# A change to a kernel

A Trainium2 kernel in Tile. Each change is traced through the code before it is run; then its result is given, and at the end why.

## The inputs

From the reference program:

~~~python
D_MODEL = 2048
BATCH = 1
SEQ = 512
DEPTH = 1
CTX_LEN = 256
GRID_W = 64
N_DIR = 2
MIX_WIDTH = D_MODEL
GLA_HEADS = 4
GLA_WIDTH = MIX_WIDTH // 2
GLA_DV = GLA_WIDTH // GLA_HEADS
GLA_DK = GLA_DV // 2
GLA_LR = 16
GLA_NORMALIZER = 16.0
MLSTM_HEADS = 4
MLSTM_WIDTH = MIX_WIDTH - GLA_WIDTH
MLSTM_DV = MLSTM_WIDTH // MLSTM_HEADS
MLSTM_DK = MLSTM_DV // 2
CHUNK = 64
D_FF = 128 * ((8 * D_MODEL // 3 + 127) // 128)
CONV_K = 3
EPS = 1e-6
PROJ_SIZES = (GLA_HEADS * GLA_DK, GLA_HEADS * GLA_DK, GLA_WIDTH, GLA_WIDTH, GLA_LR,
              MLSTM_HEADS * MLSTM_DK, MLSTM_HEADS * MLSTM_DK, MLSTM_WIDTH, MLSTM_WIDTH,
              N_DIR * 2 * MLSTM_HEADS)
PROJ_WIDTH = sum(PROJ_SIZES)
PROJ_SPLITS = tuple(int(s) for s in np.cumsum(PROJ_SIZES)[:-1])
kernel_name = 'hymba_gla_mlstm_convffn_prefix_block'
_drawn_inputs = setup_inputs
def setup_inputs(seed: int = 0) -> dict:
    key = jax.random.key(seed)
    ks = jax.random.split(key, 20)
    f32 = jnp.float32
    L = DEPTH
    def nrm(k, shape, s):
        return jax.random.normal(k, shape, f32) * s
    gate_base = jnp.array([0.0, 3.0], f32)[None, None, :, None]
    return {
        'x': nrm(ks[0], (BATCH, SEQ, D_MODEL), 1.0),
        'c': nrm(ks[1], (BATCH, D_MODEL), 1.0),
        'ctx': nrm(ks[2], (BATCH, CTX_LEN, D_MODEL), 1.0),
        'c_ctx': nrm(ks[3], (D_MODEL,), 1.0),
        'w_mod': nrm(ks[4], (L, D_MODEL, 6 * D_MODEL), D_MODEL ** -0.5),
        'b_mod': nrm(ks[5], (L, 6 * D_MODEL), 0.01),
        'g_norm1': 1.0 + nrm(ks[6], (L, D_MODEL), 0.05),
        'g_norm2': 1.0 + nrm(ks[7], (L, D_MODEL), 0.05),
        'w_in': nrm(ks[8], (L, D_MODEL, PROJ_WIDTH), D_MODEL ** -0.5),
        'gla_w_lr': nrm(ks[9], (L, N_DIR, GLA_LR, GLA_HEADS * GLA_DK), GLA_LR ** -0.5),
        'gla_b_lr': nrm(ks[10], (L, N_DIR, GLA_HEADS * GLA_DK), 0.1),
        'mlstm_b_gate': gate_base + nrm(ks[11], (L, N_DIR, 2, MLSTM_HEADS), 0.1),
        'gla_g_norm': 1.0 + nrm(ks[12], (L, GLA_DV), 0.05),
        'mlstm_g_norm': 1.0 + nrm(ks[13], (L, MLSTM_DV), 0.05),
        'w_out': nrm(ks[14], (L, MIX_WIDTH, D_MODEL), MIX_WIDTH ** -0.5),
        'w_up': nrm(ks[15], (L, D_MODEL, 2 * D_FF), D_MODEL ** -0.5),
        'conv_w': nrm(ks[16], (L, CONV_K, CONV_K, D_FF), 1.0 / CONV_K),
        'conv_b': nrm(ks[17], (L, D_FF), 0.01),
        'w_down': nrm(ks[18], (L, D_FF, D_MODEL), D_FF ** -0.5),
        'g_final': 1.0 + nrm(ks[19], (D_MODEL,), 0.05),
    }
def setup_inputs(seed=0):
    import zlib
    import numpy as np
    out = dict(_drawn_inputs(seed))
    spreads = {}
    factors = {'b_mod': 2.802,
     'gla_b_lr': 2.848,
     'gla_g_norm': 3.113,
     'mlstm_g_norm': 4.485,
     'conv_b': 21.515}
    for name, (base, spread) in spreads.items():
        noise = np.random.default_rng([zlib.crc32(name.encode()), seed]).standard_normal(out[name].shape)
        drawn = base * np.exp(spread * noise) if base else spread * noise
        out[name] = __import__('jax').numpy.asarray(drawn.astype(out[name].dtype))
    for name, factor in factors.items():
        out[name] = (out[name] * factor).astype(out[name].dtype)
    return out
~~~

## The kernel

This version passes the check below. Parts that the changes do not touch are left out, as marked.

~~~python
from contextlib import ExitStack
import numpy as np
import concourse.bacc as bacc
import concourse.bass as bass
import concourse.tile as tile
from concourse import mybir
from concourse._compat import with_exitstack
from concourse.bass_utils import run_bass_kernel_spmd
F32 = mybir.dt.float32
F32R = mybir.dt.float32r
BF16 = mybir.dt.bfloat16
U8 = mybir.dt.uint8
AF = mybir.ActivationFunctionType
ALU = mybir.AluOpType
PSUM = bass.MemoryType.PSUM
P = 128
HW = 256
D = 2048
KT = D // P
KP = KT // 2
T = 512
TJ = T // P
TC = 256
CJ = TC // P
H = 4
DK = 128
DV = 256
ROWS, GW = 8, 64
FF = 5504
NF = FF // P
EPS = 1e-6
SCALE = DK ** -0.5
DECAY = 1.0 / 16.0
LEVELS = [1, 2, 4, 8, 16, 32, 64]
QUADS = [3] + [4] * 10
NQ = len(QUADS)
GLA_COLS = {"q": 0, "k": 512, "v": 1024, "g": 2048, "lr": 3072}
ML_COLS = {"q": 3088, "k": 3600, "v": 4112, "g": 5136, "lr": 6160}
C_LS, C_US, C_SEG = (P * i for i in range(3))
C_SA = C_SEG + T
C_ID = C_SA + 96
C_ONE = C_ID + P
C_LO = C_ONE + 1
C_END = C_LO + 64
def constants():
    c = np.zeros((P, C_END), np.float32)
    i = np.arange(P)
    c[:, C_ID : C_ID + P] = np.eye(P)
    c[:, C_LS : C_LS + P] = i[:, None] > i[None, :]
    c[:, C_US : C_US + P] = i[:, None] < i[None, :]
    c[:, C_SEG : C_SEG + T] = np.arange(T) % P > 0
    c[:, C_SA : C_SA + 96] = i[:, None] % 32 == np.arange(96)[None, :] % 32
    c[:, C_ONE] = 1.0
    c[64:96, C_LO] = -1.0
    c[32:64, C_LO + 1] = c[97, C_LO + 1] = -1.0
    return c
def picks():
    c = np.zeros((96, P), np.float32)
    for t in range(2):
        for d in range(2):
            for r in range(4):
                c[[16 + 8 * d + 4 * t + r, 80 + 8 * d + 4 * t + r], 36 * t + 32 * d + r] = 1.0
    c[0:36, 72:108] = np.eye(36)
    return c
def masks():
    m = np.zeros((P, len(LEVELS), P), np.float32)
    a, z = np.arange(P)[:, None], np.arange(P)[None, :]
    for n, b in enumerate(LEVELS):
        m[:, n, :] = (a // (2 * b) == z // (2 * b)) & (a // b != z // b)
    return m
@with_exitstack
def block_kernel(ctx: ExitStack, tc: tile.TileContext, a: dict, out: bass.AP):
    nc = tc.nc
    V, S, G, PE = nc.vector, nc.scalar, nc.gpsimd, nc.tensor
    def pool(stack, name, bufs=1, space=None, waits="pool"):
        if space is None:
            return stack.enter_context(tc.tile_pool(name=name, bufs=bufs, reuse_waits=waits))
        return stack.enter_context(tc.tile_pool(name=name, bufs=bufs, space=space, reuse_waits=waits))
    def sub(o, x, y):
        V.tensor_tensor(out=o, in0=x, in1=y, op=ALU.subtract)
    def mul(o, x, y):
        return V.tensor_tensor(out=o, in0=x, in1=y, op=ALU.mult).ins
    def add(o, x, y):
        V.tensor_tensor(out=o, in0=x, in1=y, op=ALU.add)
    cast = [None]
    def split(hi, lo, x):
        cast[0] = S.copy(hi, x).ins
        return V.tensor_tensor(out=lo, in0=x, in1=hi.bitcast(F32), op=ALU.subtract).ins
    pinned = [False]
    def mm(*args, **kw):
        ins = PE.matmul(*args, **kw)
        if pinned[0]:
            tc.keep_in_program_order(ins)
    def tr(*args):
        ins = PE.transpose(*args)
        if pinned[0]:
            tc.keep_in_program_order(ins)
    def mm3(o, ah, al, bh, bl, start, stop, **kw):
        mm(o, ah, bh, start=start, stop=False, **kw)
        mm(o, ah, bl, start=False, stop=False, **kw)
        mm(o, al, bh, start=False, stop=stop, **kw)
    keep = pool(ctx, "keep")
    cst = keep.tile([P, C_END], F32, name="cst")
    cols = keep.tile([P, 148], F32, name="cols")
    msk = keep.tile([P, len(LEVELS), P], U8, name="msk")
    mtot = keep.tile([P, 128], F32, name="mtot")
    few = keep.tile([P, 128], F32, name="few")
    eps, gate_shift = few[:, 0:1], few[:, 4:7]
    modc = {n: keep.tile([P, KT], F32, name=f"mod{n}") for n in (2, 3, 4, 5)}
    V.memset(eps, EPS)
    yp = pool(ctx, "yp")
    st_a = ExitStack()
    wraw = pool(st_a, "wraw", 4)
    mod_raw = []
    mods_done = set()
    mod_turn = [0]
    crow = [None]
    whi = pool(st_a, "whi", 2)
    wlo = pool(st_a, "wlo", 2)
    actp = pool(st_a, "actp")
    st_p = ExitStack()
    psA = pool(st_p, "psA", 6, PSUM)
    psB = pool(st_p, "psB", 2, PSUM)
    wts = [wraw, whi, wlo]
    banks8 = []
    def cc(off, n=P, p=P):
        return cst[0:p, off : off + n]
    ident = cc(C_ID)
    ones = cst[:, C_ONE : C_ONE + 1].to_broadcast([P, P])
    gn1, gn2, gnf, gnh = cols[:, 0:16], cols[:, 16:32], cols[:, 128:144], cols[:, 144:148]
    bmod = cols[:, 32:128]
    def acc(name, shape=(P, T)):
        return (banks8[0] if banks8 else psA).tile(list(shape), F32, name=name, tag="acc")
    def psb(name, shape=(P, T)):
        return banks8[0].tile(list(shape), F32, name=name, tag="acc") if banks8 else \
            psB.tile(list(shape), F32, name=name, tag="psb")
    def ytile(k, name, shape=(P, T), dtype=F32):
        return yp.tile(list(shape), dtype, name=name, tag=f"y{k}")
    def acttile(k, part, name):
        return actp.tile([P, T], F32R, name=name, tag=f"a{part}{k}")
    last_rsqrt = [None, None]
    def mean_rsqrt(s, n, v, t, o):
        S.activation(t, s, AF.Ln, scale=1.0 / n, bias=eps[0 : s.shape[0], :])
        V.tensor_scalar(out=v, in0=s, scalar1=1.0 / n, scalar2=EPS, op0=ALU.mult, op1=ALU.add)
        last_rsqrt[0] = S.activation(o, t, AF.Exp, scale=-0.5).ins
        V.scalar_tensor_tensor(out=t, in0=o, scalar=-0.5, in1=o, op0=ALU.mult, op1=ALU.mult)
        mul(t, t, v)
        last_rsqrt[1] = V.scalar_tensor_tensor(out=o, in0=t, scalar=1.5, in1=o, op0=ALU.add, op1=ALU.mult).ins
# ... lines 149 to 151 left out
    def fill():
        credit[0] += rate[0]
        while credit[0] >= 1:
            credit[0] -= 1
            if fillers:
                fillers.pop(0)()
    def load_raw(src, name, n=2, w=512):
        raw = wts[0].tile([P, n, w], F32, name=f"raw_{name}", tag="raw")
        nc.sync.dma_start(raw, src)
        return raw
    def split_new(x, name, shape, at=1):
        hi = wts[at].tile([P, *shape], F32R, name=f"hi_{name}", tag=f"hi{at}")
        lo = wts[at + 1].tile([P, *shape], F32R, name=f"lo_{name}", tag=f"lo{at}")
        parted[0] = split(hi, lo, x)
        return hi, lo
    def load_split(src, name, n=2, w=512, queue=()):
        raw = load_raw(src, name, n, w)
        with tc.high_priority(), behind(queue):
            parts = split_new(raw, name, (n, w))
        fill()
        return parts
    def behind(queue):
        stack = ExitStack()
        for ins in queue:
            stack.enter_context(tc.issue_after(ins))
        return stack
    def load_sums(src, name, queue=()):
        x = load_raw(src, name).rearrange("p a (b c) -> p (a b) c", c=HW)
        s = wts[5].tile([P, 4, HW], F32, name=f"sum_{name}", tag="sum")
        with tc.high_priority(), behind(queue):
            plain = split_new(x[:, 0:3, :], f"a{name}", (3, HW), 3)
            add(s[:, 0:2, :], x[:, 0:3:2, :], x[:, 3:4, :].to_broadcast([P, 2, HW]))
            add(s[:, 2, :], s[:, 1, :], x[:, 0, :])
            add(s[:, 3, :], s[:, 2, :], x[:, 1, :])
            sums = split_new(s, f"b{name}", (4, HW))
        return plain, sums
    def unit_steps(src, name, xh, xl, accs, kps=range(KP), queue={}):
        n = len(accs)
        for kp in kps:
            wh, wl = load_split(src[kp], f"{name}_{kp}", w=P * n, queue=queue.get(kp, ()))
            for i in range(n):
                for kk in range(2):
                    k = 2 * kp + kk
                    mm3(accs[i], wh[:, kk, P * i : P * i + P], wl[:, kk, P * i : P * i + P],
                        xh[k], xl[k], k == 2 * kps[0], k == 2 * kps[-1] + 1)
                yield 1.36
    def unit(src, name, xh, xl, n=4):
        accs = [acc(f"{name}_{i}") for i in range(n)]
        for _ in unit_steps(src, name, xh, xl, accs):
            pass
        return accs
    def weave(stages, steps):
        debt = 0.0
        for need in stages:
            debt += need
            while debt > 0:
                took = next(steps, None)
                if took is None:
                    debt = 0.0
                    break
                debt -= took
    def mod_load(region, n):
        raws = []
        for q in range(4):
            raws.append((wraw if q == 3 else mraw).tile([P, 4, 256], F32, name=f"raw_m{region}_{n}_{q}", tag="raw"))
            nc.sync.dma_start(raws[q], a["w_mod1"][region, n, q])
        return raws
    def mod_rows(region, n, raws):
        bank = psb(f"ps_m{region}_{n}")
        ps = bank[:, 0:256]
        for q in range(4):
            for g in range(4):
                mm(ps[32 * g : 32 * g + 32, :], cact[:, 4 * q + g, :], raws[q][:, g, :],
                   start=(q == 0), stop=(q == 3), skip_group_check=True)
        rows = tmp.tile([P, 256], F32, name=f"rows_m{region}_{n}", tag="rows")
        with tc.high_priority():
            S.copy(rows, ps)
        return bank, rows
    def mod_cols(region, n, bank, rows):
        pt = bank[:, 256:512].rearrange("p (b c) -> p b c", b=2)
        for b in range(2):
            tr(pt[:, b, :], rows[:, P * b : P * b + P], ident)
        ks = slice(2 * n, 2 * n + 2)
        o = (scol if region == 1 else shcol)[:, ks, :]
        with tc.high_priority():
            V.tensor_reduce(out=o, in_=pt.rearrange("p b (g c) -> p b c g", g=4)[:, :, 0:2, :], axis=mybir.AxisListType.X,
                            op=ALU.add)
            finish_cols(region, n)
    def finish_cols(region, n):
        ks = slice(2 * n, 2 * n + 2)
        o = (scol if region == 1 else shcol)[:, ks, :]
        if region == 1:
            for k in (2 * n, 2 * n + 1):
                V.tensor_scalar(out=scol[:, k, :], in0=scol[:, k, :], scalar1=bp1[:, k : k + 1],
                                scalar2=gn1[:, k : k + 1], op0=ALU.add, op1=ALU.mult)
        else:
            add(o, o, bmod[:, ks].unsqueeze(2).to_broadcast([P, 2, 2]))
    def mod_tile(name):
        if mod_raw:
            return mod_raw[-1].tile([P, 2, T], F32, name=name, tag="raw")
        mod_turn[0] ^= 1
        return wtile(name, ("sc", "qi")[mod_turn[0]], 2, T)
    def mod_chunk(region, k, i):
        name = f"m{region}_{k}_{i}"
        raw = mod_tile(f"raw_{name}")
        nc.sync.dma_start(raw, a["w_mod2"][i, region - 2, k])
        x = raw.rearrange("p a b -> p (a b)")
        at = 2 * (KT * (region - 2) + k) + i
        with tc.issue_after(parted[0]):
            V.scalar_tensor_tensor(out=x, in0=x, scalar=1.0, in1=crow[0], op0=ALU.mult, op1=ALU.mult,
                                   accum_out=mtot[:, at : at + 1])
    def mod_end(region):
        mods_done.add(region)
        o = modc[region]
        m = mtot[:, 2 * KT * (region - 2) : 2 * KT * (region - 1)].rearrange("p (k i) -> p k i", i=2)
        add(o, m[:, :, 0], m[:, :, 1])
        add(o, o, bmod[:, 16 * region : 16 * region + 16])
        if region == 4:
            V.scalar_tensor_tensor(out=o, in0=o, scalar=1.0, in1=gn2, op0=ALU.add, op1=ALU.mult)
    def spread(o, at):
        nc.gpsimd.dma_start(o, bass.AP(crow_d.tensor, crow_d.offset + KP * P * at, [[0, P], [1, KP * P]]))
    def mod_row(i):
        crow[0] = accp.tile([P, KP * P], F32, name=f"crow{i}", tag="sums")
        spread(crow[0], i)
    both_rows = [None]
    def last_rows(i):
        both_rows[0] = hcp.tile([P, 2, KP * P], F32, name=f"rows{i}", tag="hc67")
        for n in range(2):
            spread(both_rows[0][:, n, :], 2 * n + i)
    def last_load(i, r):
        raws = []
        for n in range(2):
            raws.append(mraw.tile([P, KP * P], F32, name=f"raw_n{i}{r}{n}", tag="raw"))
            nc.sync.dma_start(raws[n], a["w_mod0"][i, r, n])
        return raws
    def last_sums(i, r, raws, step):
        n, c = step // 2, step % 2
        at = 8 * r + 4 * n + 2 * c + i
        o = raws[n] if c else tmp.tile([P, KP * P], BF16, name=f"none{i}{r}{n}", tag="sq")
        V.scalar_tensor_tensor(out=o, in0=raws[n], scalar=1.0, in1=both_rows[0][:, c, :], op0=ALU.mult,
                               op1=ALU.mult, accum_out=mtot[:, at : at + 1])
    def last_end():
        ks = slice(KT - 2, KT)
        m = mtot[:, 0:16].rearrange("p (r n c i) -> p r n c i", r=2, n=2, c=2)
        for r, o in enumerate((shcol, scol)):
            add(o[:, ks, :], m[:, r, :, :, 0], m[:, r, :, :, 1])
        finish_cols(0, KP - 1)
        finish_cols(1, KP - 1)
    def mod_fillers(regions):
        fillers.append(lambda: mod_row(0))
        for i in range(2):
            for region in regions:
                fillers.extend(lambda r=region, k=k, i=i: mod_chunk(r, k, i) for k in range(KT))
                if i:
                    fillers.append(lambda r=region: mod_end(r))
            if i == 0:
                fillers.extend([lambda: mod_row(1)] + [lambda: None] * 4)
    def project_chunk(kp, wh, wl, o, g, first=0, last=KT - 1):
# ... lines 310 to 324 left out
    BANKS = [(P, T)] * 2 + [(P, 2, DV)] * 2 + [(P, DK + DV)] * 2
    def project_steps(h, banks):
        for kp in range(KP):
            rate[0] = 1.25 if h > H else 0
            wh, wl = load_split(a["w_heads"][h, kp], f"h{h}_{kp}")
            for g in range(6):
                project_chunk(kp, wh, wl, banks[g], g)
                yield (1.36, 1.36, 1.44, 1.44, 1.04, 1.04)[g]
    def early_group(kp, g, w, sums):
# ... lines 334 to 336 left out
        if g < 4 and kp in (0, EARLY):
            pl, tag = (actp, f"ah{KT - 4 + g}") if kp == 0 else (yp, f"y{4 + g}")
            o = sums[g] = pl.tile(list(BANKS[g]), F32, name=f"e{kp}_{g}", tag=tag)
        scale = SCALE if g == 0 else 1.0
# ... lines 341 to 345 left out
    def early_pair(w, sums):
        (wh, wl), ps = w, [psb(f"a1_0_{g}", BANKS[g]) for g in range(2)]
        for n, (ws, xs) in enumerate(((wh, hx[0]), (wl, hx[0]), (wh, hx[1]))):
            for k in range(2):
                for g in range(2):
                    mm(ps[g], ws[:, k, P * g : P * g + P], xs[k], start=(n == 0 and k == 0), stop=(n == 2 and k == 1))
        for g in range(2):
            sums[g] = actp.tile(list(BANKS[g]), F32, name=f"e0_{g}", tag=f"ah{KT - 4 + g}")
            with tc.high_priority():
                S.activation(sums[g], ps[g], AF.Copy, scale=SCALE if g == 0 else 1.0)
    early_both = []
    def silu_rows():
        cr = [tmp.tile([2 * KT, P], F32, name=f"cr{i}", tag="rows") for i in range(2)]
        nc.sync.dma_start(cr[0], a["c_row"])
        S.activation(cr[1], cr[0], AF.Exp, scale=-1.0)
        V.tensor_scalar(out=cr[1], in0=cr[1], scalar1=1.0, scalar2=None, op0=ALU.add)
        V.reciprocal(out=cr[1], in_=cr[1])
        mul(cr[1], cr[0], cr[1])
        nc.gpsimd.dma_start(crow_d, cr[1])
    def project_first():
        banks = [acc(f"a0_{g}", BANKS[g]) for g in range(6)]
        both = accp.tile([P, CJ, T], F32, name="e0_c", tag="sums")
# ... lines 368 to 412 left out
        def last_step(kp, half, g):
            what = turns.get((kp, half))
            if what and g < 4:
                last_sums(*what, lasts[what], g)
            if what == (1, 0) and g == 4:
                last_end()
        for kp in range(1, KP):
# ... lines 420 to 452 left out
                        raws[0] = mod_load(0, kp + 2)
                    if (kp, 1) in loads:
                        lasts[loads[kp, 1]] = last_load(*loads[kp, 1])
                if g == 3 and kp + 2 < KP - 1:
                    mod_cols(1, kp + 2, *rows)
        return banks, sums
    st_h = ExitStack()
    states = pool(st_h, "states")
    glr = states.tile([98, T + TC], F32R, name="glr")
    acol = states.tile([P, 2, CJ + TJ, H], F32, name="acol")
    thr = states.tile([P, 2, TJ, H], F32, name="thr")
    gcol = states.tile([P, 2, TJ, H], F32, name="gcol")
    wc = states.tile([P, 2, CJ + 2 * TJ - 2, H], F32, name="wc")
    pick = states.tile([96, 128], F32R, name="pick")
    negg = [states.tile([36, T], F32R, name=f"neg{p}") for p in "hl"]
    bg = states.tile([36, 24], F32, name="bg")[:, 0:2]
    accp = pool(st_h, "accp")
    dram = ctx.enter_context(tc.tile_pool(name="dram", bufs=1, space=bass.MemoryType.DRAM))
    crow_d = dram.tile([2 * KT, P], F32, name="crow_d", tag="crow")
    st_hc = ExitStack()
    hcp = pool(st_hc, "hcp")
    hx = ([], [])
    hc = ([], [])
    late_hc = []
    EARLY = 4
    st_0 = ExitStack()
    xp = pool(st_0, "xp")
    tmp = pool(st_0, "tmp0", 2)
    mraw = pool(st_0, "mraw", 7)
    wsm = xp.tile([P, KT, 32], F32, name="wsm")
    cact = xp.tile([P, KT, 32], F32, name="cact")
    cv = xp.tile([P, 32], F32, name="cv")
    ce = xp.tile([P, 32], F32, name="ce")
    bp1 = xp.tile([P, KT], F32, name="bp1")
    scol = xp.tile([P, KT, 2], F32, name="scol")
    shcol = xp.tile([P, KT, 2], F32, name="shcol")
    rstd = xp.tile([P, T + TC], F32, name="rstd")
    nc.sync.dma_start(cv, a["cvec"])
    xl = [ytile(k, f"xl{k}") for k in range(KT)]
    xcp = [actp.tile([P, 2, TC], F32, name=f"xc{j}", tag=f"al{KT // 2 + j}") for j in range(KT // 2)]
    xc = [xcp[k // 2][:, k % 2, :] for k in range(KT)]
    for k in range(KT):
        nc.sync.dma_start(xl[k], a["xT"][k])
    nc.sync.dma_start(cst[:, C_ID : C_LO + 2], a["consts"][:, C_ID : C_LO + 2])
    nc.sync.dma_start(cols, a["cols"])
    S.preload_act_table_set("natural_log_exp_and_others")
    S.activation(ce, cv, AF.Exp, scale=-1.0)
    V.tensor_scalar(out=ce, in0=ce, scalar1=1.0, scalar2=None, op0=ALU.add)
    V.reciprocal(out=ce, in_=ce)
    V.memset(cact, 0.0)
    mul(cact[:, :, 0], cv[:, 0:16], ce[:, 0:16])
    mul(cact[:, :, 1], cv[:, 16:32], ce[:, 16:32])
    V.tensor_scalar(out=bp1, in0=bmod[:, 16:32], scalar1=1.0, scalar2=None, op0=ALU.add)
    def stream_rstd(xs, o, name, n):
        tot = xp.tile([P, T], F32, name=f"sq_{name}", tag="sqs")
        for k, x in enumerate(xs):
            if k == 0:
                sq = tot
            elif len(xs) == KT:
                tag = f"ah{1 + k}" if k < 11 else f"al{k - 9}"
                sq = actp.tile([P, T], F32, name=f"sq_{name}{k}", tag=tag)
            else:
                sq = tmp.tile([P, T], F32, name=f"sq_{name}{k}", tag="sq")
# ... lines 516 to 521 left out
        var = tmp.tile([P, n], F32, name=f"var_{name}", tag="sq")
        scr = tmp.tile([P, n], F32, name=f"scr_{name}", tag="sq")
        mean_rsqrt(ps, D, var, scr, o)
    rl, rc = rstd[:, 0:T], rstd[:, T:]
    def modulate(n, streams):
        def part(x, r, k, c, hi, lo):
            S.activation(hi, x, AF.Identity, bias=shcol[:, k, c : c + 1])
            return V.scalar_tensor_tensor(out=lo, in0=x, scalar=shcol[:, k, c : c + 1], in1=hi.bitcast(F32), op0=ALU.add,
                                          op1=ALU.subtract).ins
        ks = (2 * n, 2 * n + 1)
        for k in ks:
            if "x" in streams:
                V.scalar_tensor_tensor(out=xl[k], in0=xl[k], scalar=scol[:, k, 0:1], in1=rl, op0=ALU.mult, op1=ALU.mult)
            if "c" in streams:
                V.scalar_tensor_tensor(out=xc[k], in0=xc[k], scalar=scol[:, k, 1:2], in1=rc, op0=ALU.mult, op1=ALU.mult)
        for k in ks:
            if "x" in streams:
                hx[0].append(acttile(k, "h", f"hTh{k}"))
                hx[1].append(acttile(k, "l", f"hTl{k}"))
                ins = part(xl[k], rl, k, 0, hx[0][k], hx[1][k])
            if "c" in streams:
                if k < 12:
                    hc[0].append(hcp.tile([P, TC], F32R, name=f"hch{k}"))
                    hc[1].append(hcp.tile([P, TC], F32R, name=f"hcl{k}"))
                else:
                    if k == 12:
                        late_hc.append(hcp.tile([P, 8, TC], F32R, name="hc67", tag="hc67"))
                    for i in range(2):
                        hc[i].append(late_hc[0][:, 2 * (k - 12) + i, :])
                ins = part(xc[k], rc, k, 1, hc[0][k], hc[1][k])
        return ins
    def shifted(n):
        for k in (2 * n, 2 * n + 1):
            if not 4 <= k < 8:
                S.activation(xl[k], xl[k], AF.Identity, bias=shcol[:, k, 0:1])
# ... lines 557 to 561 left out
    nc.sync.dma_start(early_w, a["w_lr"][0])
    nc.sync.dma_start(bg, a["b_gate"])
    mskf = mraw.tile([P, len(LEVELS), P], F32, name="mskf", tag="raw")
    nc.sync.dma_start(mskf, a["masks"])
# ... lines 566 to 568 left out
    pickf = mraw.tile([96, 128], F32, name="pickf", tag="raw")
# ... lines 570 to 572 left out
    def small_rows(i):
        c0, n = ((0, T), (T, TC))[i]
        ps = psb(f"glr{c0}", (96, n))
        mm(ps, cc(C_SA, 96), gm[i], start=True, stop=True)
        o = glr[0:96, c0 : c0 + n]
        with tc.high_priority():
            S.copy(o, ps)
            V.scalar_tensor_tensor(out=o, in0=o.bitcast(F32), scalar=cc(C_LO, 1, 96), in1=ps, op0=ALU.mult, op1=ALU.add)
    def split_rows(wlr, raw):
        S.copy(wlr, raw)
        V.scalar_tensor_tensor(out=wlr, in0=wlr.bitcast(F32), scalar=cc(C_LO + 1, 1, 98), in1=raw,
                               op0=ALU.mult, op1=ALU.add)
    early_wlr = ytile(14, "wlr0", (P, 2, DK), F32R)[0:98]
    pinned[0] = True
    for c0, n, hs, m in ((0, T, hx, gm[0]), (T, TC, hc, gm[1])):
        ps = psb(f"gm{c0}", (P, n))
        for k in range(KT):
            g = 32 * (k % 4)
            parts = [h[k].bitcast(F32) for h in hs]
            if hs is hx and not 4 <= k < 8:
                parts = [xl[k]]
            for i, part in enumerate(parts):
                mm(ps[g : g + 32, :], wsm[:, k, :], part, start=(k < 4 and i == 0),
                   stop=(k >= 12 and i == len(parts) - 1), skip_group_check=True)
            if c0 and k == 3:
                with tc.high_priority():
# ... lines 599 to 608 left out
    def wtile(name, tag, *shape):
        return (wkh if tag in ("qk", "v", "kn", "vn") else wk).tile([P, *shape], F32, name=name, tag=tag)
# ... lines 611 to 630 left out
    def log_sigmoid(o, ps, t):
        S.activation(t, ps, AF.Abs)
        S.activation(t, t, AF.Exp, scale=-1.0)
        S.activation(t, t, AF.Ln, bias=1.0)
        V.scalar_tensor_tensor(out=o, in0=ps, scalar=0.0, in1=t, op0=ALU.min, op1=ALU.subtract)
# ... lines 636 to 651 left out
    def gla_prep(h, out):
        wlr = early_wlr
        if h:
            raw = wtile(f"wlraw{h}", "wlraw", 2, DK)[0:98]
            nc.sync.dma_start(raw, a["w_lr"][h])
            wlr = wk.tile([98, 2, DK], F32R, name=f"wlr{h}", tag="wlr")
# ... lines 658 to 704 left out
    def crossed(ex, b, fwd):
        n = T // (2 * b)
        at, step = (b, T - b) if fwd else (0, T + b)
        return bass.AP(ex.tensor, ex.offset + at, [ex.ap[0], [2 * b, n], [step, 2], [1, b]])
    def level_decays(h, lv, bt):
        b = LEVELS[lv]
        n = T // (2 * b)
        ex = wk2.tile([P, 2, T], F32, name=f"ex{h}_{lv}", tag="ex")
# ... lines 713 to 721 left out
    def gla_ahead(h, prep):
        prep["ex"] = [level_decays(h, lv, prep["bt"]) for lv in range(2)]
    def gla(h, pair, qk, v, kn, vn, yT, prep, fill, after, pending, first=iter(())):
# ... lines 725 to 819 left out
    def ml_gates(end):
        W = T + TC
# ... lines 822 to 826 left out
        li = wk2.tile([36, W], F32, name="li", tag="ex")
        pf = wk2.tile([36, W], F32, name="pf", tag="ex")
        ab = wk.tile([36, W], F32, name="ab", tag="tmp")
        cum = wk.tile([36, W], F32, name="cum", tag="la")
# ... lines 831 to 858 left out
        dg = wk.tile([36, TJ, H], F32, name="dg", tag="st1")
# ... lines 860 to 890 left out
    def mlstm(h, _, qk, v, kn, vn, yT):
# ... lines 892 to 901 left out
        for d in range(2):
# ... lines 903 to 907 left out
            ed = wk2.tile([P, 10 * P + 6], F32, name=f"ed{h}{d}", tag="ex")
# ... lines 909 to 943 left out
        for n in range(TJ - 1):
            for d, i in ((0, n), (1, 2 - n)):
                ps = psb(f"st{h}{d}{n}", (P, DV + 2))
                mm(ps, ktt[d][:, i, :], v[i + d], start=True, stop=True)
                V.scalar_tensor_tensor(out=st[d][n + 1], in0=st[d][n], scalar=wc[:, d, CJ + 3 + n, hh : hh + 1],
                                       in1=ps, op0=ALU.mult, op1=ALU.add)
            yield 1.4
# ... lines 951 to 953 left out
        for j in range(TJ):
            for d in range(2):
# ... lines 956 to 959 left out
                dn = wtile(f"dn{h}_{j}{d}", f"dn{d}", 1)
                V.tensor_scalar(out=dn, in0=po[:, DV : DV + 1], scalar1=-1.0, scalar2=thr[:, d, j, hh : hh + 1],
                                op0=ALU.mult, op1=ALU.max)
                V.tensor_tensor(out=dn, in0=po[:, DV : DV + 1], in1=dn, op=ALU.max)
# ... lines 964 to 998 left out
    def stages(h, tiles):
        yield 2.7
        if h >= H:
            yield from mlstm(h, *tiles, yT)
        elif h + 1 < H:
            end = yield from gla(h, *tiles, yT, preps[h], (4.1, 2), gla_prep(h + 1, preps[h + 1]), ends.pop())
            gla_ahead(h + 1, preps[h + 1])
            ends.append(end)
        else:
            end = yield from gla(h, *tiles, yT, preps[h], (2.7, 1.3), iter(()), ends.pop())
            yield from ml_gates(end)
# ... lines 1010 to 1026 left out
    st_3 = ExitStack()
    gp = pool(st_3, "gp", 2)
    rp = pool(st_3, "rp")
    mod_raw.append(pool(st_3, "mraw3", 4, waits="tile"))
    rate[0] = 1.75
    for g in range(4):
        if g:
            accs = unit(a["w_gates"][g], f"ga{g}", *hx)
        for i in range(4):
            k = 4 * g + i
            sg = gp.tile([P, T], F32, name=f"sg{k}", tag="sg")
            with tc.high_priority():
                S.activation(sg, accs[i], AF.Silu if g < 2 else AF.Sigmoid)
                mul(yT[k], yT[k], sg)
    tc.keep_in_program_order(S.preload_act_table_set("natural_log_exp_and_others"))
    yh, yl, x2 = [], [], []
# ... lines 1043 to 1047 left out
    def residual(k, ps, gate, sl=slice(0, T)):
        xx = x2[k][:, sl]
        last_residual[0] = V.scalar_tensor_tensor(out=xx, in0=ps, scalar=gate[:, k : k + 1], in1=xx, op0=ALU.mult,
                                                  op1=ALU.add).ins
    last_square = [None]
    def square(k, sums, pl, tag, sl=slice(0, T), apart=True):
        n = sl.stop - sl.start
        first = not sums
        sq = pl.tile([P, n], F32, name=f"sq{tag}{k}", tag=f"{tag}s" if first else f"{tag}{k}" if k >= KT - 2 else tag)
        last_square[0] = S.activation(sq, x2[k][:, sl], AF.Square).ins
        if first or (k >= KT - 2 and apart):
            sums.append(sq)
        else:
            add(sums[0], sums[0], sq)
    def idle_products(o, x, n):
        for _ in range(n):
            mm(o, ones, x, start=True, stop=True)
    def token_rstd(sums, pl, name, n=T, idle=0):
        nj = n // P
        ps = psb(f"ps_{name}", (P, nj))
        for i, sq in enumerate(sums):
            for j in range(nj):
                mm(ps[:, j : j + 1], sq[:, P * j : P * j + P], cst[:, C_ONE : C_ONE + 1],
                   start=(i == 0 and j == 0), stop=(i == len(sums) - 1), skip_group_check=True)
        var, scr, r = (pl.tile([P, nj], F32, name=f"{t}_{name}", tag=t) for t in ("rs1", "rs2", "rs3"))
        with tc.high_priority():
# ... lines 1074 to 1080 left out
    x2d = [dram.tile([P, T], F32, name=f"x2d{k}", tag=f"x{k}") for k in range(KT)]
    sums2 = []
    st_r = ExitStack()
    bare, pre = (st_r.enter_context(tc.tile_pool(name=n, bufs=1, side="right")) for n in ("bare", "pre"))
    bh, bl, gate_w = [], [], {}
    def gate_raw(kp):
        return load_raw(a["w_up3"][0][kp], f"ug0_{kp}", w=384)
    def gate_ahead(kp):
        gate_w[kp] = [pre.tile([P, 2, 384], F32R, name=f"g{p}_{kp}", tag=f"{p}{kp}") for p in "hl"]
        split(*gate_w[kp], gate_raw(kp))
    def bare_tile(k):
        sk = modc[4][:, k : k + 1]
        for part, name in ((bh, "h"), (bl, "l")):
            part.append(bare.tile([P, T], F32R, name=f"b{name}{k}", tag=f"{name}{k}"))
        S.activation(bh[k], x2[k], AF.Copy, scale=sk)
        V.scalar_tensor_tensor(out=bl[k], in0=x2[k], scalar=sk, in1=bh[k].bitcast(F32), op0=ALU.mult, op1=ALU.subtract)
    def gate_product(i, kp, kk, xh, xl, start=False, stop=False):
        wh, wl = (w[:, kk, P * i : P * i + P] for w in gate_w[kp])
        mm3(gate_accs[i], wh, wl, xh, xl, start, stop, skip_group_check=True)
# ... lines 1100 to 1108 left out
        accs = unit(a["w_out"][n], f"wo{n}", yh, yl)
        for k in range(4 * n, 4 * n + 4):
            x2.append(ytile(k, f"x2_{k}"))
            nc.sync.dma_start(x2[k], a["xT"][k])
        with tc.high_priority():
            for i in range(4):
                residual(4 * n + i, accs[i], modc[2])
                nc.gpsimd.dma_start(x2d[4 * n + i], x2[4 * n + i])
                square(4 * n + i, sums2, rp, "sq", apart=False)
    shift_w = bare.tile([P, 384], F32, name="shift_w")
    for kp in range(2):
        raw = gate_raw(kp)
        with tc.high_priority():
            gate_w[kp] = split_new(raw, f"ug0_{kp}", (2, 384))
        for kk in range(2):
            k = 2 * kp + kk
            bk = modc[3][:, k : k + 1]
            if k == 0:
                V.tensor_scalar(out=shift_w, in0=raw[:, kk, :], scalar1=bk, scalar2=None, op0=ALU.mult)
            else:
                V.scalar_tensor_tensor(out=shift_w, in0=raw[:, kk, :], scalar=bk, in1=shift_w, op0=ALU.mult, op1=ALU.add)
    gate_accs = [acc(f"ug0_{i}") for i in range(3)]
    root = token_rstd(sums2, rp, "rms2")
# ... lines 1132 to 1138 left out
    for i in range(3):
        mm(ps[:, i : i + 1], shift_w[:, P * i : P * i + P], cst[:, C_ONE : C_ONE + 1], start=(i == 0), stop=(i == 2),
           skip_group_check=True)
    S.copy(gate_shift, ps)
    with tc.high_priority():
        r2 = next(root)
        r2s = bare.tile([P, T], F32, name="r2s", tag="h0")
# ... lines 1146 to 1148 left out
            gate_product(i, 1, kk, bh[2 + kk], bl[2 + kk], stop=kk == 1)
    pinned[0] = False
    assert not fillers
    st_3.close()
    st_h.close()
    st_a.close()
    wts[:] = [pool(ctx, n, b, waits="tile")
              for n, b in (("mraw", 4), ("mhi", 2), ("mlo", 2), ("ahi", 2), ("alo", 2), ("msum", 2))]
    bp = {"q": pool(ctx, "bq", waits="tile")}
    fp = pool(ctx, "fp", waits="tile")
    def operand(j, part, what, name, shape, dtype=F32R):
        return bp[what].tile(list(shape), dtype, name=name, tag=f"b{part}{what}{j}")
    def flat(x):
        return x.rearrange("p a b -> p (a b)")
    bq = [[operand(j, part, "q", f"bq{part}{j}", (P, 4, HW)) for j in range(KP)] for part in "hl"]
    h2 = [[flat(b[k // 2][:, 2 * (k % 2) : 2 * (k % 2) + 2, :]) for k in range(KT)] for b in bq]
    normed = {}
    def kept(bi):
        tc.keep_in_program_order(bi)
    def weigh(k):
        return V.scalar_tensor_tensor(out=x2[k], in0=x2[k], scalar=modc[4][:, k : k + 1], in1=r2, op0=ALU.mult, op1=ALU.mult)
    def upper(k):
        return S.activation(h2[0][k], x2[k], AF.Identity, bias=modc[3][:, k : k + 1])
    def lower(k):
        return V.scalar_tensor_tensor(out=h2[1][k], in0=x2[k], scalar=modc[3][:, k : k + 1], in1=h2[0][k].bitcast(F32),
                                      op0=ALU.add, op1=ALU.subtract)
    def settle(i):
        return V.tensor_tensor(out=gate_accs[i], in0=gate_accs[i], in1=r2s, op=ALU.mult)
# ... lines 1177 to 1187 left out
    def half(k, i):
        return x2[k][:, HW * i : HW * i + HW]
    def rest(j):
        return half(4 * (j // 2) + 2, j % 2)
    def token_sums(j):
        k0, k1 = 2 * j, 2 * j + 1
        for k in (k0, k1):
            S.activation(x2[k], x2[k], AF.Identity, bias=modc[3][:, k : k + 1])
        sub(half(k0, 0), half(k0, 1), half(k0, 0))
        sub(half(k0, 1), half(k0, 1), half(k1, 1))
        sub(half(k1, 1), half(k1, 1), half(k0, 0))
        split(flat(bt[0][j][:, 0:2, :]), flat(bt[1][j][:, 0:2, :]), x2[k0])
        sub(rest(j), half(k1, 1), half(k1, 0))
        split(bt[0][j][:, 2, :], bt[1][j][:, 2, :], half(k1, 1))
    def token_last(j):
        split(bq[0][j][:, 1, :], bq[1][j][:, 1, :], rest(j))
    cwt = fp.tile([P, NF, 9], F32, name="cwt")
    cbt = fp.tile([P, 152], F32, name="cbt")[:, 0:NF]
    nc.sync.dma_start(cwt, a["conv_w"])
    nc.sync.dma_start(cbt, a["conv_b"])
    pads = fp.tile([P, 4, ROWS + 2, GW + 2], F32, name="pads")
    G.memset(pads, 0.0)
    gs = {}
    def seven(src, name, queue=()):
        ps = [acc(f"{name}_{n}", (P, 2, HW)) for n in range(7)]
        for kp in range(KP):
            w = load_sums(src[kp], f"{name}_{kp}", queue if kp < 3 else ())
            for o, (g, s, b, c) in zip(ps, PRODUCTS):
                for m in range(2):
                    ms = slice(P * m, P * m + P)
                    mm3(o[:, m, :], w[g][0][:, s, ms], w[g][1][:, s, ms], b[0][kp][:, c, :], b[1][kp][:, c, :],
                        kp == 0 and m == 0, kp == KP - 1, skip_group_check=True)
        return ps
    def four(ps, name, put):
        p1, p2, p4, p6, p7, p5, p3 = ps
        u, v = ytile(9, f"u_{name}", (P, 2, HW)), ytile(11, f"v_{name}", (P, 2, HW))
        with tc.high_priority():
            S.copy(u, p1)
            put(0, 0, u, p2, ALU.add)
            sub(u, u, p6)
            sub(v, p7, u)
            put(1, 0, v, p4, ALU.subtract)
            put(1, 1, v, p5, ALU.add)
            sub(u, u, p5)
            put(0, 1, u, p3, ALU.add)
    def first_f(q):
        return 4 * q - 1 if q else 0
    def up_gate(q):
        if q == 0:
            for kp in range(2, KP):
                if kp not in gate_w:
                    gate_w[kp] = load_split(a["w_up3"][0][kp], f"ug0_{kp}", w=384, queue=normed[9])
                for i in range(3) if kp < KP - 1 else reversed(range(3)):
                    for kk in range(2):
                        k = 2 * kp + kk
                        gate_product(i, kp, kk, h2[0][k], h2[1][k], stop=k == KT - 1)
            with tc.high_priority():
                for i, ps in enumerate(gate_accs):
                    S.activation(pads[:, i, 1 : ROWS + 1, 1 : GW + 1], ps.rearrange("p (r c) -> p r c", c=GW), AF.Identity,
                                 bias=gate_shift[:, i : i + 1])
        else:
            def put(mh, th, x, ps, op):
                V.tensor_tensor(out=pads[:, 2 * mh : 2 * mh + 2, 1 + 4 * th : 5 + 4 * th, 1 : GW + 1],
                                in0=x.rearrange("p m (r c) -> p m r c", c=GW),
                                in1=ps.rearrange("p m (r c) -> p m r c", c=GW), op=op)
            four(seven(a["w_up4"][2 * q - 2], f"ug{q}"), f"ug{q}", put)
    def convolve(q):
        convs = []
        for i in range(QUADS[q]):
            f = first_f(q) + i
            t = ytile((8, 12, 13)[i] if q == 0 else 8 + 2 * i, f"cv{f}")
            t3 = t.rearrange("p (r c) -> p r c", c=GW)
            for tap in range(9):
                src = pads[:, i, tap // 3 : tap // 3 + ROWS, tap % 3 : tap % 3 + GW]
                w = cwt[:, f, tap : tap + 1]
                if tap == 0:
                    S.activation(t3, src, AF.Identity, scale=w, bias=cbt[:, f : f + 1])
                else:
                    V.scalar_tensor_tensor(out=t3, in0=src, scalar=w, in1=t3, op0=ALU.mult, op1=ALU.add)
# ... lines 1267 to 1269 left out
    def product(q, convs, i):
        if q == 0:
            gh, gl = (ytile((4, 5, 7, 15, 2, 6)[2 * i + n], f"g{p}{i}", dtype=F32R) for n, p in enumerate("hl"))
        elif q == NQ - 1:
            gh, gl = (operand(4 + i, p, "t", f"g{p}{first_f(q) + i}", (P, T)) for p in "hl")
        else:
            gh, gl = (ytile(2 * i + n, f"g{p}{first_f(q) + i}", dtype=F32R) for n, p in enumerate("hl"))
        split(gh, gl, convs[i])
        gs[first_f(q) + i] = (gh, gl)
    def up_val(q, convs, queue):
        def put(mh, th, x, ps, op):
            t = ytile(13, f"t{q}_{mh}{th}", (P, 2, HW))
            V.tensor_tensor(out=t, in0=x, in1=ps, op=op)
            for i in range(2):
                c = convs[2 * mh + i][:, HW * th : HW * th + HW]
                mul(c, c, t[:, i, :])
            if (mh, th) in ((1, 1), (0, 1)):
                for i in range(2):
                    product(q, convs, 2 * mh + i)
        four(seven(a["w_up4"][2 * q - 1], f"uv{q}", queue), f"uv{q}", put)
    def down_block(q, blk, by_f=False):
        accs = [acc(f"dn{q}_{blk}_{i}") for i in range(4)]
        fs = list(range(first_f(q), first_f(q) + QUADS[q]))
        for p in range(0, len(fs), 2):
            pair = fs[p : p + 2]
            wh, wl = load_split(a["w_down"][blk][:, pair[0] : pair[0] + len(pair), :], f"d{pair[0]}_{blk}", n=len(pair))
            order = [(i, ff) for i in range(4) for ff in range(len(pair))]
            if by_f:
                order = [(i, ff) for ff in range(len(pair)) for i in range(4)]
            for i, ff in order:
                f = pair[ff]
# ... lines 1301 to 1303 left out
    def down_sums(q, blks, by_f=False):
        for blk in blks:
            accs = down_block(q, blk, by_f and blk == blks[0])
            with tc.high_priority():
                for i in range(4):
                    k = 4 * blk + i
                    name = f"st{q}_{k}"
                    t = ytile(15 if q else 0, name) if i == 3 else stp.tile([P, T], F32, name=name, tag="st")
                    S.activation(t, accs[i], AF.Copy, scale=modc[5][:, k : k + 1])
                    nc.gpsimd.dma_start(x2d[k], t, accum_op=ALU.add)
    up_gate(0)
    st_r.close()
    bp["t"] = pool(ctx, "bt", waits="tile")
    stp = pool(ctx, "stp", 3, waits="tile")
    bt = [[operand(j, part, "t", f"bt{part}{j}", (P, 3, HW)) for j in range(KP)] for part in "hl"]
    PRODUCTS = ((0, 0, bq, 0), (0, 1, bq, 2), (0, 2, bq, 1), (1, 2, bt, 2), (1, 0, bt, 1), (1, 1, bt, 0), (1, 3, bq, 3))
    st_p.close()
    banks8.append(pool(ctx, "psM", 8, PSUM, waits="tile"))
    for j in reversed(range(KP)):
        token_sums(j)
    vals = []
    accs = [acc(f"uv0_{i}") for i in range(3)][::-1]
    for _ in unit_steps(a["w_up3"][1], "uv0", *h2, accs, [*range(2, KP), 0, 1], {2: normed[15], 3: normed[3]}):
# ... lines 1327 to 1344 left out
    q = NQ - 1
    fs = list(range(first_f(q), NF))
    xf = [operand(j, "h", "q", f"xf{j}", (P, 2, T), F32) for j in range(KP)]
    x2 = [xf[k // 2][:, k % 2, :] for k in range(KT)]
# ... lines 1349 to 1351 left out
    class Late:
        at = {}
        def tile(self, shape, dtype, name, tag):
            n = self.at.setdefault(tag, len(self.at))
            return ytile((n + 8) % 16, name, shape, dtype)
    sqp = Late()
    sums3 = [[], []]
# ... lines 1359 to 1371 left out
    for n, f in enumerate(fs):
        raw = wts[0].tile([P, T], F32, name=f"raw_dl{f}", tag="raw")
        wh, wl = (operand(n, part, "t", f"dl{part}{f}", (P, T)) for part in "hl")
        nc.sync.dma_start(raw, a["w_down"][3][:, f, :])
        with tc.high_priority():
            split(wh, wl, raw)
        wd.append((wh, wl))
    def out_tile(hf, j):
        shape, name = [P, 2, T // 2], f"o{hf}_{2 * j}"
        if hf == 0:
            return operand(j, "l", "q", name, shape, F32)
        pl, tag = (wts[0], "raw") if j < 4 else (wts[1], "hi1") if j < 6 else (wts[2], "lo1")
        return pl.tile(shape, F32, name=name, tag=tag)
    def scaled(hf, r3):
        sl = halves[hf]
        r3s = sqp.tile([P, T // 2], F32, name=f"r3s{hf}", tag=f"r3s{hf}")
# ... lines 1388 to 1414 left out
    for hf, sl in enumerate(halves):
        accs = [acc(f"dl{hf}_{i}", (P, T // 2)) for i in range(4)]
        order = [(n, i) for n in range(len(fs)) for i in range(4)]
        if hf == 1:
            order = [(n, i) for i in range(4) for n in range(len(fs))]
        for at, (n, i) in enumerate(order):
            if hf and at in (4, 8):
# ... lines 1422 to 1427 left out
            mm3(accs[i], wd[n][0][:, P * i : P * i + P], wd[n][1][:, P * i : P * i + P],
                gh[:, sl], gl[:, sl], n == 0, n == len(fs) - 1)
        with tc.high_priority():
            for i in range(4):
# ... lines 1432 to 1444 left out
def arrange(x, c, ctx, c_ctx, w_mod, b_mod, g_norm1, g_norm2, w_in, gla_w_lr, gla_b_lr, mlstm_b_gate,
            gla_g_norm, mlstm_g_norm, w_out, w_up, conv_w, conv_b, w_down, g_final):
    def col(v):
        return v.reshape(-1, P).T
    def blocks(w, n):
        return w.reshape(-1, 2, P, n).transpose(0, 2, 1, 3)
# ... lines 1451 to 1479 left out
    r["w_lr"] = lr.reshape(2, 98, H, DK).transpose(2, 1, 0, 3)
    bg = np.zeros((36, 2), np.float32)
    for d in range(2):
        bg[32 * d : 32 * d + H] = mlstm_b_gate[0, d].T
    r["b_gate"] = bg
    r["w_out"] = np.stack([blocks(w_out[:, 512 * n : 512 * n + 512], 512) for n in range(4)])
    up = np.stack([blocks(w_up[:, FF * s + 384 + 512 * q : FF * s + 896 + 512 * q], 512)
# ... lines 1487 to 1493 left out
def build(nc, arrays):
    ins = {k: nc.dram_tensor(f"in_{k}", v.shape, mybir.dt.from_np(v.dtype), kind="ExternalInput").ap()
           for k, v in arrays.items()}
    out = nc.dram_tensor("out_0", (2, KP, P, 2, T // 2), F32, kind="ExternalOutput").ap()
    with tile.TileContext(nc) as tc:
        block_kernel(tc, ins, out)
def kernel(**inputs):
    arrays = arrange(**{k: np.asarray(v) for k, v in inputs.items()})
    nc = bacc.Bacc("TRN2", target_bir_lowering=False, num_devices=1, dynamic_dma_scratch_size=1024)
    build(nc, arrays)
    r = run_bass_kernel_spmd(nc, [{f"in_{k}": v for k, v in arrays.items()}], core_ids=[0])
    return r.results[0]["out_0"].transpose(0, 4, 1, 3, 2).reshape(1, T, D)
~~~

## The check

Each version is built for the chip and then run in the instruction-level simulator with its race detector on. The run must end, and the outputs must be finite and agree with the reference within bounds. A version can fail by a data race, a semaphore race, a deadlock, NaN or inf, wrong values, a read of memory that it has not written, or a refusal by the build. The simulator fills memory that was never written with NaN and refuses most reads of bytes that still belong to an earlier tile. Tile gives a tile its slot at its first write; tiles of one tag take their slots in the order in which the code first writes them, while other ready work may be reordered; a deadlock over slots is found when the kernel is built.

## Change 1, to the kernel above

~~~diff
--- before.py
+++ after.py
@@ -99,6 +99,9 @@
         mm(o, ah, bh, start=start, stop=False, **kw)
         mm(o, ah, bl, start=False, stop=False, **kw)
         mm(o, al, bh, start=False, stop=stop, **kw)
+    def slots(pl, sizes):
+        for tag, n in sizes:
+            pl.tile([P, n], F32, name=f"slot_{tag}", tag=tag)
     keep = pool(ctx, "keep")
     cst = keep.tile([P, C_END], F32, name="cst")
     cols = keep.tile([P, 148], F32, name="cols")
@@ -109,6 +112,7 @@
     modc = {n: keep.tile([P, KT], F32, name=f"mod{n}") for n in (2, 3, 4, 5)}
     V.memset(eps, EPS)
     yp = pool(ctx, "yp")
+    slots(yp, [("pad", 8)] + [(f"y{k}", T + {3: 16, 15: 104}.get(k, 0)) for k in range(KT)])
     st_a = ExitStack()
     wraw = pool(st_a, "wraw", 4)
     mod_raw = []
@@ -118,6 +122,7 @@
     whi = pool(st_a, "whi", 2)
     wlo = pool(st_a, "wlo", 2)
     actp = pool(st_a, "actp")
+    slots(actp, [(f"a{p}{k}", T + (16 if (p, k % 2) == ("l", 1) else 0)) for kp in range(KP) for p in "hl" for k in (2 * kp, 2 * kp + 1)])
     st_p = ExitStack()
     psA = pool(st_p, "psA", 6, PSUM)
     psB = pool(st_p, "psB", 2, PSUM)
@@ -1155,6 +1160,7 @@
     wts[:] = [pool(ctx, n, b, waits="tile")
               for n, b in (("mraw", 4), ("mhi", 2), ("mlo", 2), ("ahi", 2), ("alo", 2), ("msum", 2))]
     bp = {"q": pool(ctx, "bq", waits="tile")}
+    slots(bp["q"], [(f"b{part}q{j}", 2 * T + 16) for part in "hl" for j in range(KP)])
     fp = pool(ctx, "fp", waits="tile")
     def operand(j, part, what, name, shape, dtype=F32R):
         return bp[what].tile(list(shape), dtype, name=name, tag=f"b{part}{what}{j}")
@@ -1314,6 +1320,7 @@
     up_gate(0)
     st_r.close()
     bp["t"] = pool(ctx, "bt", waits="tile")
+    slots(bp["t"], [("pad", 24)] + [(f"b{part}t{j}", 3 * HW + 16) for part in "hl" for j in range(KP)])
     stp = pool(ctx, "stp", 3, waits="tile")
     bt = [[operand(j, part, "t", f"bt{part}{j}", (P, 3, HW)) for j in range(KP)] for part in "hl"]
     PRODUCTS = ((0, 0, bq, 0), (0, 1, bq, 2), (0, 2, bq, 1), (1, 2, bt, 2), (1, 0, bt, 1), (1, 1, bt, 0), (1, 3, bq, 3))
~~~

### Trace

1. Hunks, in order.
 - A helper `slots(pl, sizes)` calls `pl.tile([P, n], F32, ...)` per tag and issues no instruction.
 - `yp`: tag `pad` (8 floats) and `y0`..`y15` at 512 floats, with `y3` at 528 and `y15` at 616.
 - `actp`: tags `ah0`..`al15` at 512 floats, odd `al` at 528.
 - `bq`: 16 tags at 1040 floats.
 - `bt`: tag `pad` (24 floats) and 16 tags at 784 floats.
 - No semaphore, PSUM bank or index changes.

2. Do the new names meet the old tags? `ytile` uses `f"y{k}"` and `acttile` uses `f"a{part}{k}"`. `operand` uses `f"b{part}{what}{j}"`, so `bhq0` and `blt7`. The slot lists spell `y0`, `ah0`, `bhq0` and `bht0`. They match, so each call only raises a tag's maximum size.

3. Can an unwritten tile hold the single slot of its tag and block the real one? A tile takes its slot at its first write. `slot_y0` has no write and no reader, so `xl[0]`, the first written `y0` tile, finds the slot free. The same holds for `slot_bhq0` ahead of `bq` and `slot_bht0` ahead of `bt`. No deadlock follows.

4. Could a real tile read the padding? `bq` tiles remain `(P, 4, HW)`, 1024 of 1040 floats. `bt` tiles remain `(P, 3, HW)`, 768 of 784. `xl[15]` remains 512 of 616. Views such as `flat(b[k // 2][:, ...])` come from the tile's own shape. No access reaches the pad bytes, so neither NaN nor a stale read arises.

5. Operand legality: starts move by multiples of 32 bytes, so 4-byte element alignment stays. Partitions are untouched.

6. Does the space still suffice? Growth per partition:
 - `yp`: 32 + 64 + 416 = 512.
 - `actp`: 8 × 64 = 512.
 - `bq`: 16 × 64 = 1024.
 - `bt`: 96 + 16 × 64 = 1120.

 The last phase holds `keep`, `yp`, six weight pools, `bq`, `fp`, `bt` and `stp`.
 - `keep`: `cst` 1057 floats, 4228 padded to 4256; `cols` 608; `msk` 896; `mtot` 512; `few` 512; `modc` 256. Sum 7040.
 - `yp`: 32768 + 512 = 33280.
 - weights: `mraw` 4 × 4096, `mhi` and `mlo` 2 × 4096 each, `ahi` and `alo` 2 × 3072 each, `msum` 2 × 4096. Sum 53248.
 - `bq`: 16 × 4160 = 66560.
 - `fp`: `cwt` 1568, `cbt` 608, `pads` 10560. Sum 12736.
 - `bt`: 96 + 16 × 3136 = 50272.
 - `stp`: 3 × 2048 = 6144.

 Total 229280. Before the change it was 226624.

7. What is the limit? The Trainium skill's SBUF page gives 224 KiB active per partition, 229376 bytes, less the DMA-descriptor scratch. `kernel` sets `dynamic_dma_scratch_size=1024`. If that is bytes per partition, as the default 16 KiB carveout is, 228352 bytes remain. The old last phase leaves 1728. The new one exceeds it by 928.

8. Is the first phase a second case? Printed tiles:
 - `keep` 7040, `yp` 33280.
 - `wraw` 16384, `whi` 8192, `wlo` 8192, `actp` 66048.
 - `states` 8608: `glr` 3072, `acol` 192, `thr` 128, `gcol` 128, `wc` 384, `pick` 512, `negg` 4096, `bg` 96.
 - `accp` 4096, `hcp` 24576 + 8192.
 - `xp` 9792: `wsm` 2048, `cact` 2048, `cv` and `ce` 256, `bp1` 64, `scol` and `shcol` 256, `rstd` 3072, `sqs` 2048.
 - `tmp` 2 × (2048 + 1024) = 6144, `mraw` 28672.

 The sum is 229216, against 228192 before. The old sum fits 228352 with 160 bytes spare; the new one is over by 864. Parts of `project_first` and `stream_rstd` are left out and could only add to this.

9. Could the `bare` and `pre` phase matter? `keep`, `yp`, weights, `bq` and `fp` come to 172864, leaving 55488 under 228352. The number of `gate_ahead` calls is left out, so no total forms. It adds nothing to the finding.

10. What remains uncertain: both new totals lie under the full 229376, by 96 and 160 bytes. If the scratch did not come out of the same partition bytes, both might fit, and if a never-written tile did not enlarge its tag, everything would fit. The tag rule sizes slots to the largest of all tiles with the tag, which counts the unwritten ones.

11. Weighing: slot order, operand bounds and alignment all close. The one fault found is space. The two phases added up in steps 6 and 8 pass the limit left after the 1024-byte scratch, on every schedule and at build time. The forecast is a refusal by the build for lack of SBUF, with real doubt about how the scratch is counted.

Verdict before the run: the build refuses it (chance of passing: 42 in 100).

### Result

The version was refused by the build.

~~~text
ValueError: Not enough space for pool "mraw" with 28 kb per partition, max_allocated=0 in MemoryType.SB. There was 27.125 kb per partition left
  Pool allocated at kernel.py:77
  line 1510, in kernel: build(nc, arrays)
  line 1506, in build: block_kernel(tc, ins, out)
~~~

## Trying a fix

Step 8 found it: `mraw` needs 28672 bytes, 27776 remain, 896 short; the 1024 added bytes met a spare of 128. Step 7's last phase also overflows. Shortening unused tails of `cst`, `few`, `cbt` and `y15` frees both while every padded slot stays.

~~~diff
--- before.py
+++ after.py
@@ -42,5 +42,5 @@
 C_ONE = C_ID + P
 C_LO = C_ONE + 1
-C_END = C_LO + 64
+C_END = C_LO + 2
 def constants():
     c = np.zeros((P, C_END), np.float32)
@@ -108,10 +108,10 @@
     msk = keep.tile([P, len(LEVELS), P], U8, name="msk")
     mtot = keep.tile([P, 128], F32, name="mtot")
-    few = keep.tile([P, 128], F32, name="few")
+    few = keep.tile([P, 8], F32, name="few")
     eps, gate_shift = few[:, 0:1], few[:, 4:7]
     modc = {n: keep.tile([P, KT], F32, name=f"mod{n}") for n in (2, 3, 4, 5)}
     V.memset(eps, EPS)
     yp = pool(ctx, "yp")
-    slots(yp, [("pad", 8)] + [(f"y{k}", T + {3: 16, 15: 104}.get(k, 0)) for k in range(KT)])
+    slots(yp, [("pad", 8)] + [(f"y{k}", T + {3: 16, 15: 8}.get(k, 0)) for k in range(KT)])
     st_a = ExitStack()
     wraw = pool(st_a, "wraw", 4)
@@ -1209,5 +1209,5 @@
         split(bq[0][j][:, 1, :], bq[1][j][:, 1, :], rest(j))
     cwt = fp.tile([P, NF, 9], F32, name="cwt")
-    cbt = fp.tile([P, 152], F32, name="cbt")[:, 0:NF]
+    cbt = fp.tile([P, NF], F32, name="cbt")
     nc.sync.dma_start(cwt, a["conv_w"])
     nc.sync.dma_start(cbt, a["conv_b"])
~~~

`keep` shrinks by 736, `yp` and `actp` grow by 640: the first phase gains 96 and `mraw` fits. With `bq` plus 1024 and `cbt` minus 416, the `bare` phase is level. `bt` adds 1120, so the last phase totals 227744, 608 below 228352. The risk is a left-out line using `few` past column 7; printed uses stop at 6. A pass is likely. Chance of passing: 86 in 100.

The patched version passed the check.

The pass confirms that enough space was freed; the patched version was not run on a chip. The patch cures the fault for the check and gives up 96 of the 104 floats added to `y15`. No hunk was tested alone, nor was "Step 7's last phase also overflows" reached by a run. Cutting `few` and the tail of `cst` rested partly on left-out lines, which might have used those columns. `bg`, sliced to 2 of its 24 columns, is another place to trim.

## Why change 1 failed

The deciding rule is Tile's, and the refusal bears it out: a tag's slots are sized to the largest tile of that tag, and the `slot_` tiles count though nothing writes them. SBUF pools that are open together share one budget.

On a chip. The build refuses this version, so no program exists and nothing reaches a chip.

The trace in hindsight. Step 8 decided it, with the limit of step 7, and its cause is right. Step 8 is false in "`wc` 384": 2 × 8 × 4 floats are 256 bytes, so `states` is 8480, not 8608. The printed sum becomes 229088, not 229216, and 228064 before, not 228192. Against 228352 that is 736 over, not 864; the message gives 896, so with that limit 160 bytes lie outside the printed sum. The old spare was 128, not 160. Step 10's "160" becomes 288 for the printed tiles. Step 2's "only raises a tag's maximum size" is false for `pad`, a new slot. The run settles step 10's doubt about never-written tiles; it fits the scratch reading without proving it. Step 7's overflow in the last phase was not reached. The patched version builds, so its own last phase fits, which does not show that the failing one overflowed there.

To carry over. When a change pads tags or adds pad slots in a pool that stays open, add up in bytes the growth of every phase that overlaps it, counting never-written tiles, and compare each with the spare of that same phase.
